# RoPE half-swap in the attention prologue: ScalarE partition-shift copies replaced by DMAs on the Activation queue, with the shared semaphore rescaled

A Trainium2 kernel in raw Bass, reviewed for correctness before it was run.

## The reference

~~~python
import jax, jax.numpy as jnp
from jax import lax
import numpy as np
D_MODEL = 1024
BATCH = 1
SEQ = 512
DEPTH = 2
CHUNK = 64
N_META = 16
WINDOW = 128
WINDOW_CHUNKS = WINDOW // CHUNK
HEAD_DIM = 64
ATTN_WIDTH = D_MODEL // 2
N_Q_HEADS = ATTN_WIDTH // HEAD_DIM
N_KV_HEADS = max(1, N_Q_HEADS // 4)
GQA_GROUP = N_Q_HEADS // N_KV_HEADS
KV_WIDTH = N_KV_HEADS * HEAD_DIM
ROPE_THETA = 10000.0
POOL_WIDTH = D_MODEL - ATTN_WIDTH
POOL_SIZES = (2, 4, 8, 16)
N_POOL_GROUPS = len(POOL_SIZES)
POOL_GROUP = POOL_WIDTH // N_POOL_GROUPS
IN_WIDTH = ATTN_WIDTH + 2 * KV_WIDTH + POOL_WIDTH
MIX_WIDTH = ATTN_WIDTH + POOL_WIDTH
D_FF = ((8 * D_MODEL // 3 + 127) // 128) * 128
CONV_WIDTH = 3
EPS = 1e-6
NEG_INF = -1e30
kernel_name = "hymba_swa_sink_pool_convffn"
def rms_norm(x, g):
    xf = x.astype(jnp.float32)
    y = xf * lax.rsqrt(jnp.mean(xf * xf, axis=-1, keepdims=True) + EPS)
    return (y * g.astype(jnp.float32)).astype(x.dtype)
def rope_tables(length):
    inv = 1.0 / (ROPE_THETA ** (jnp.arange(0, HEAD_DIM, 2, dtype=jnp.float32) / HEAD_DIM))
    ang = jnp.arange(length, dtype=jnp.float32)[:, None] * inv[None, :]
    return jnp.cos(ang), jnp.sin(ang)
def apply_rope(x, cos, sin):
    xf = x.astype(jnp.float32)
    x1, x2 = jnp.split(xf, 2, axis=-1)
    c = cos[None, :, None, :]
    s = sin[None, :, None, :]
    return jnp.concatenate([x1 * c - x2 * s, x2 * c + x1 * s], axis=-1).astype(x.dtype)
def sink_softmax(s, sink):
    sk = sink.astype(jnp.float32)[..., None]
    m = jnp.maximum(jnp.max(s, axis=-1, keepdims=True), sk)
    p = jnp.exp(s - m)
    return p / (jnp.sum(p, axis=-1, keepdims=True) + jnp.exp(sk - m))
def window_stack(t, n_chunks):
    tp = jnp.pad(t, ((0, 0), (WINDOW_CHUNKS - 1, 0), (0, 0), (0, 0), (0, 0)))
    return jnp.concatenate([tp[:, i:i + n_chunks] for i in range(WINDOW_CHUNKS)], axis=2)
def sliding_sink_attention(q, k, v, sinks):
    B, L = q.shape[:2]
    nc = (L - N_META) // CHUNK
    sk = sinks.reshape(N_KV_HEADS, GQA_GROUP)
    km, vm = k[:, :N_META], v[:, :N_META]
    qm = q[:, :N_META].reshape(B, N_META, N_KV_HEADS, GQA_GROUP, HEAD_DIM)
    s_m = jnp.einsum('bqkgd,bmkd->bqkgm', qm, km, preferred_element_type=jnp.float32)
    p_m = sink_softmax(s_m, sk).astype(v.dtype)
    o_m = jnp.einsum('bqkgm,bmkd->bqkgd', p_m, vm).reshape(B, N_META, N_Q_HEADS * HEAD_DIM)
    qr = q[:, N_META:].reshape(B, nc, CHUNK, N_KV_HEADS, GQA_GROUP, HEAD_DIM)
    kr = k[:, N_META:].reshape(B, nc, CHUNK, N_KV_HEADS, HEAD_DIM)
    vr = v[:, N_META:].reshape(B, nc, CHUNK, N_KV_HEADS, HEAD_DIM)
    kw = window_stack(kr, nc)
    vw = window_stack(vr, nc)
    s_meta = jnp.einsum('bcqkgd,bmkd->bcqkgm', qr, km, preferred_element_type=jnp.float32)
    s_win = jnp.einsum('bcqkgd,bcnkd->bcqkgn', qr, kw, preferred_element_type=jnp.float32)
    chunk_idx = jnp.arange(nc)[:, None]
    back = jnp.repeat(jnp.arange(WINDOW_CHUNKS - 1, -1, -1), CHUNK)[None, :]
    valid = (chunk_idx - back) >= 0
    s_win = jnp.where(valid[None, :, None, None, None, :], s_win, NEG_INF)
    p = sink_softmax(jnp.concatenate([s_meta, s_win], axis=-1), sk).astype(v.dtype)
    o_r = (jnp.einsum('bcqkgm,bmkd->bcqkgd', p[..., :N_META], vm)
           + jnp.einsum('bcqkgn,bcnkd->bcqkgd', p[..., N_META:], vw))
    o_r = o_r.reshape(B, nc * CHUNK, N_Q_HEADS * HEAD_DIM)
    return jnp.concatenate([o_m, o_r], axis=1)
def multiscale_pool(u, w_pool, scale):
    B, L = u.shape[:2]
    uf = u.astype(jnp.float32).reshape(B, L, N_POOL_GROUPS, POOL_GROUP)
    cs = jnp.cumsum(uf, axis=1)
    t = jnp.arange(L)
    outs = []
    for gi, w in enumerate(POOL_SIZES):
        c = cs[:, :, gi]
        prev = jnp.pad(c, ((0, 0), (w, 0), (0, 0)))[:, :L]
        cnt = jnp.minimum(t + 1, w).astype(jnp.float32)[None, :, None]
        outs.append((c - prev) / cnt - uf[:, :, gi])
    pooled = jnp.stack(outs, axis=2).astype(u.dtype)
    y = jnp.einsum('blgc,gcd->blgd', pooled, w_pool).reshape(B, L, POOL_WIDTH)
    return y * scale
def causal_dwconv(h, w, b):
    L = h.shape[1]
    hp = jnp.pad(h, ((0, 0), (CONV_WIDTH - 1, 0), (0, 0)))
    y = b
    for i in range(CONV_WIDTH):
        y = y + hp[:, i:i + L] * w[i]
    return y
def setup_inputs(seed: int = 0) -> dict:
    key = jax.random.key(seed)
    ks = jax.random.split(key, 17)
    def nrm(k, shape, scale):
        return scale * jax.random.normal(k, shape, jnp.float32)
    return {
        "x": nrm(ks[0], (BATCH, SEQ, D_MODEL), 1.0),
        "meta_tokens": nrm(ks[1], (N_META, D_MODEL), 1.0),
        "attn_norm_g": 1.0 + nrm(ks[2], (DEPTH, D_MODEL), 0.02),
        "w_in": nrm(ks[3], (DEPTH, D_MODEL, IN_WIDTH), D_MODEL ** -0.5),
        "q_norm_g": 1.0 + nrm(ks[4], (DEPTH, HEAD_DIM), 0.02),
        "k_norm_g": 1.0 + nrm(ks[5], (DEPTH, HEAD_DIM), 0.02),
        "sinks": nrm(ks[6], (DEPTH, N_Q_HEADS), 0.5),
        "w_pool": nrm(ks[7], (DEPTH, N_POOL_GROUPS, POOL_GROUP, POOL_GROUP), POOL_GROUP ** -0.5),
        "pool_scale": 1.0 + nrm(ks[8], (DEPTH, POOL_WIDTH), 0.02),
        "w_out": nrm(ks[9], (DEPTH, MIX_WIDTH, D_MODEL), MIX_WIDTH ** -0.5),
        "ffn_norm_g": 1.0 + nrm(ks[10], (DEPTH, D_MODEL), 0.02),
        "w_gate": nrm(ks[11], (DEPTH, D_MODEL, D_FF), D_MODEL ** -0.5),
        "w_up": nrm(ks[12], (DEPTH, D_MODEL, D_FF), D_MODEL ** -0.5),
        "conv_w": nrm(ks[13], (DEPTH, CONV_WIDTH, D_FF), CONV_WIDTH ** -0.5),
        "conv_b": nrm(ks[14], (DEPTH, D_FF), 0.01),
        "w_down": nrm(ks[15], (DEPTH, D_FF, D_MODEL), D_FF ** -0.5),
    }
def reference(x, meta_tokens, attn_norm_g, w_in, q_norm_g, k_norm_g, sinks, w_pool,
              pool_scale, w_out, ffn_norm_g, w_gate, w_up, conv_w, conv_b, w_down):
    B = x.shape[0]
    meta = jnp.broadcast_to(meta_tokens.astype(x.dtype)[None], (B, N_META, x.shape[-1]))
    h = jnp.concatenate([meta, x], axis=1)
    L = h.shape[1]
    cos, sin = rope_tables(L)
    q_scale = HEAD_DIM ** -0.5
    splits = [ATTN_WIDTH, ATTN_WIDTH + KV_WIDTH, ATTN_WIDTH + 2 * KV_WIDTH]
    for l in range(DEPTH):
        xn = rms_norm(h, attn_norm_g[l])
        proj = xn @ w_in[l]
        q, k, v, u = jnp.split(proj, splits, axis=-1)
        q = q.reshape(B, L, N_Q_HEADS, HEAD_DIM)
        k = k.reshape(B, L, N_KV_HEADS, HEAD_DIM)
        v = v.reshape(B, L, N_KV_HEADS, HEAD_DIM)
        q = apply_rope(rms_norm(q, q_norm_g[l]), cos, sin) * q_scale
        k = apply_rope(rms_norm(k, k_norm_g[l]), cos, sin)
        attn = sliding_sink_attention(q, k, v, sinks[l])
        pool = multiscale_pool(u, w_pool[l], pool_scale[l])
        h = h + jnp.concatenate([attn, pool], axis=-1) @ w_out[l]
        xn = rms_norm(h, ffn_norm_g[l])
        g = causal_dwconv(xn @ w_gate[l], conv_w[l], conv_b[l])
        h = h + (jax.nn.gelu(g, approximate=False) * (xn @ w_up[l])) @ w_down[l]
    return h[:, N_META:]
_drawn_inputs = setup_inputs
def setup_inputs(seed=0):
    import zlib
    import numpy as np
    out = dict(_drawn_inputs(seed))
    spreads = {}
    factors = {'attn_norm_g': 3.397,
     'q_norm_g': 8.0,
     'k_norm_g': 8.0,
     'sinks': 8.0,
     'pool_scale': 3.806,
     'ffn_norm_g': 2.938,
     'conv_b': 8.0}
    for name, (base, spread) in spreads.items():
        noise = np.random.default_rng([zlib.crc32(name.encode()), seed]).standard_normal(out[name].shape)
        drawn = base * np.exp(spread * noise) if base else spread * noise
        out[name] = __import__('jax').numpy.asarray(drawn.astype(out[name].dtype))
    for name, factor in factors.items():
        out[name] = (out[name] * factor).astype(out[name].dtype)
    return out
~~~

## The kernel before

This version passed the check below.

Parts that the change does not touch are left out, as marked.

~~~python
import concourse.bass as bass
from concourse import mybir
from contextlib import ExitStack
D_MODEL, SEQ, DEPTH = 1024, 512, 2
CHUNK, N_META, HEAD_DIM = 64, 16, 64
N_Q_HEADS, N_KV_HEADS = 8, 2
ATTN_WIDTH = N_Q_HEADS * HEAD_DIM
KV_WIDTH = N_KV_HEADS * HEAD_DIM
POOL_WIDTH = D_MODEL - ATTN_WIDTH
POOL_SIZES = (2, 4, 8, 16)
IN_WIDTH = ATTN_WIDTH + 2 * KV_WIDTH + POOL_WIDTH
D_FF = ((8 * D_MODEL // 3 + 127) // 128) * 128
EPS = 1e-6
ROPE_THETA = 10000.0
P = 128
L = N_META + SEQ
HALF = L // 2
TAIL0 = N_META - 4
TAIL_HALF = (L - TAIL0) // 2
KT = D_MODEL // P
FT = D_FF // P
FI = FT // 2
UC = 2 * P
PAD = max(POOL_SIZES)
NCH = SEQ // CHUNK
NB = NCH + 1
NKEY = N_META + 2 * CHUNK
NWIN = NCH - 1
META_ROWS = P // 4
U_KV, U_Q, U_U23, U_U01, U_POOL, U_OUT = 0, 1, 3, 4, 5, 6
U_FFN = U_OUT + D_MODEL // UC
CHUNKS = [(0, 4), (4, 8), (8, FI)]
PLAN = [("plain", u) for u in range(U_FFN)]
# ... lines 34 to 36 left out
UNITS = len(PLAN)
UNIT_OF = {item: u for u, item in enumerate(PLAN)}
DOWNS = 8
REST0, REST1 = CHUNKS[2]
PRODUCTS = {"P1": (0, 0, (0, 0), ((0, 0),)), "P2": (0, 1, (0, 1), ((0, 0),)), "P3": (2, 2, (1, 0), ((0, 1),)),
            "P4": (3, 6, (1, 1), ((1, 0),)), "P5": (1, 3, (1, 0), ((1, 1),)), "P6": (1, 4, (0, 0), ((0, 1),)),
            "P7": (2, 5, (0, 0), ((1, 0), (1, 1)))}
W_OF = {"P1": ("ext", 0), "P2": ("ext", 1), "P4": ("ext", 2), "P5": ("base", 0), "P6": ("base", 1), "P3": ("base", 2),
        "P7": ("base", 3)}
ORDER = ("P1", "P5", "P2", "P6", "P3", "P4", "P7")
FIRST_ORDER = ("P1", "P2", "P5", "P4", "P6", "P3", "P7")
R_AG, R_FG, R_PS, R_CW = 0, KT, 2 * KT, 2 * KT + 4
R_CB = R_CW + 3 * FT
R_QG, R_KG = R_CB + FT, R_CB + FT + 1
NPAR = R_KG + 1
C_ID, C_BLK, C_ONE, C_CNT, C_COS, C_SIN = 0, P, 2 * P, 3 * P, 3 * P + 4 * PAD, 3 * P + 4 * PAD + L
NCONST = C_SIN + L
FILL = [("u2a", KT), ("u2b", KT), ("u1a", KT), ("m3a", 1), ("m3b", 1), ("u1b", KT), ("u0a", KT), ("u0b", KT), ("m2a",
        1), ("m2b", 1), ("m1a", 1), ("m1b", 1), ("m0a", 1), ("m0b", 1)]
FILL_ROWS = [(name, k) for name, rows in FILL for k in range(rows)]
OUT_PARTS = [(0, (7, 6), (0, 1)), (0, (0, 1, 2, 3), (0,)), (1, (7, 6), (0, 1)), (1, (0, 1, 2, 3), (0,)), (0, (5,), (0, 1)),
             (1, (5,), (0, 1)), (0, (4,), (0, 1)), (1, (4,), (0, 1)), (0, (0, 1, 2, 3), (1,)), (1, (0, 1, 2, 3), (1,))]
class Psum:
    PROLOGUE = [2, 2, 1, 1, 1, 1]
# ... lines 61 to 81 left out
def build_trunk(nc, x, meta_tokens, attn_norm_g, w_in, q_norm_g, k_norm_g, sinks, w_pool, pool_scale,
                w_out, ffn_norm_g, w_gate, w_up, conv_w, conv_b, w_down, const, out):
    f32, f32r = mybir.dt.float32, mybir.dt.float32r
    ALU, ACT, AX = mybir.AluOpType, mybir.ActivationFunctionType, mybir.AxisListType
    ps = Psum()
    with ExitStack() as ctx:
        def sb(stack, name, shape, dt=f32):
            return stack.enter_context(nc.sbuf_tensor(name, shape, dt))
        def sem(name):
            return ctx.enter_context(nc.semaphore(name))
# ... lines 92 to 112 left out
        with ExitStack() as sc:
# ... lines 114 to 128 left out
            q_scale = sb(sc, "q_scale", [P, NB, 2, N_KV_HEADS])
            sine = v_T[:]
            rot_c = sb(sc, "rot_c", [P, L])
            rot_s = [sb(sc, "rot_s", [P, L]), sumsq]
            k_win = sb(sc, "k_win", [P, N_KV_HEADS, NWIN, NKEY])
            probs = sb(sc, "probs", [P, 2, 4, NKEY])
# ... lines 135 to 162 left out
        slot = [ctx.enter_context(nc.psum_tensor(f"slot{s}", [P, 2, 512], f32)) for s in range(4)]
# ... lines 164 to 203 left out
        sine_ready = sem("sine_ready")
        rots_ready = sem("rots_ready")
        q_ready = sem("q_ready")
        rotc_ready = sem("rotc_ready")
# ... lines 208 to 227 left out
        X_SLOT, X_FILL = (2, 3, 0, 1), (1, 1, 2, 1)
        ROTATED = ["q0", "k", "q1", "q2", "q3"]
        GROUPS = (3, 2, 1, 0)
        HALF_TILES = [(g, half) for g in GROUPS[1:] for half in range(2)]
# ... lines 232 to 347 left out
        BLOCKS = [(0, N_META), (N_META, N_META + CHUNK)] + [(N_META + c * CHUNK, NKEY) for c in range(1, NCH)]
# ... lines 349 to 855 left out
            def last_tile(e, rows, dst, tokens):
                for k in rows:
                    for w, a in ((w_hi, m_rest[0]), (w_hi, m_rest[1]), (w_lo, m_rest[0])):
                        ins = nc.tensor.matmul(dst, w[unit % 2][:, k, e * P:(e + 1) * P], a[:, k, tokens],
                                               start=k == 0 and w is w_hi and a is m_rest[0], stop=k == n - 1 and w is w_lo)
                return ins
            pe.wait_ge(lo_split[unit % 2], slot_turn(last, unit) + 2)
            s = open_slot("down6", last)
            last_tile(0, range(n), slot[s][:, 0, 0:SEQ], slice(N_META, L)).then_inc(filled[s], 1)
            for k in (4, 5):
                pe.wait_ge(evac[ps.slot(f"down{k}")], ps.before(f"down{k}", last) + 1)
            for t in range(SEQ // P):
                pe.wait_ge(y_first, t + 1)
                turned(t, (4, 5), slot[t][:, 1, 0:2 * P])
            s = open_slot("down7", last)
            last_tile(1, range(n), slot[s][:, 0, 0:SEQ // 2], slice(N_META, N_META + SEQ // 2)).then_inc(filled[s], 1)
            pe.wait_ge(evac[ps.slot("down6")], ps.before("down6", last) + 1)
            for t in range(SEQ // P):
                turned(t, (6,), slot[t][:, 1, 2 * P:3 * P]).then_inc(yt_most, 1)
            end = slot[ps.slot("down4")][:, 0, 0:SEQ // 2]
            last_tile(1, range(n - 2), end, slice(N_META + SEQ // 2, L))
            pe.wait_ge(evac[ps.slot("down7")], ps.before("down7", last) + 1)
            for t in range(2):
                ins = turned(t, (7,), slot[ps.slot("down5")][:, 0, t * P:(t + 1) * P])
            ins.then_inc(yt_ends[0], 1)
            last_tile(1, range(n - 2, n), end, slice(N_META + SEQ // 2, L)).then_inc(tail_filled, 1)
            pe.wait_ge(tail_added, 1)
            for t in range(2, 4):
                ins = turned(t, (7,), slot[ps.slot("down6")][:, 0, (t - 2) * P:(t - 1) * P])
            ins.then_inc(yt_ends[1], 1)
        @block.gpsimd
        def _(pool):
            for src, r in ((q_norm_g, R_QG), (k_norm_g, R_KG)):
                for half in range(2):
                    pool.dma_start(par_in[r:r + 1, :, half * HEAD_DIM:(half + 1) * HEAD_DIM],
                                   src.rearrange("(a l) d -> a l d", a=1)).then_inc(qk_loaded, 16)
            for l in range(DEPTH):
                for jp in range(2):
                    pool.dma_start(sink_in[jp * 64:(jp + 1) * 64, l],
                                   sinks[l].rearrange("(kv jp j) -> jp kv j", jp=2, j=2)[jp]
                                   .partition_broadcast(64)).then_inc(sink_loaded, 16)
            pool.wait_ge(const_loaded, 16)
            for l in range(DEPTH):
                if l == 0:
                    pool.wait_ge(prep_ready, 1)
                pool.wait_ge(filled[ps.slot("k")], ps.before("k", l) + 1)
                pads = Chain(pool, pool_run, l, 1)
                nc.gpsimd.memset(u_sb[:, :, 0:PAD], 0.0)
                nc.gpsimd.memset(run_a[:, 0:PAD], 0.0)
                nc.gpsimd.memset(v_meta[:], 0.0).then_inc(vmeta_zero, 1)
                nc.gpsimd.memset(probs_pad[:], 0.0).then_inc(probs_zero, 1)
                pads.link(nc.gpsimd.memset(run_b[:, 0:PAD], 0.0))
                steps = Chain(pool, pool_rot, l, 10 + 4)
                def rotated(n):
                    name = ROTATED[n]
                    if n > 0:
                        pool.wait_ge(*rotated_before(l, n))
                    if name == "k":
                        pool.wait_ge(headn_ready, l + 1)
                        nc.gpsimd.tensor_tensor(rot_c[:], k_dup[:, 0], cos, ALU.mult).then_inc(rotc_ready, 1)
                        return
                    j = int(name[1])
                    pool.wait_ge(evac[ps.slot(name)], ps.before(name, l) + 1)
                    pool.wait_ge(qtab_ready, l + 1)
                    steps.link(nc.gpsimd.tensor_tensor(rot_c[:], head[:, j % 2], q_cos, ALU.mult))
                    pool.wait_ge(rots_ready, l * 5 + (n + 1))
                    kv, cols = j // 2, slice(j % 2 * CHUNK, (j % 2 + 1) * CHUNK)
                    chunks = [r[:, N_META:].rearrange("p (b q) -> p b q", q=CHUNK) for r in (rot_c, rot_s[n % 2])]
                    nc.gpsimd.tensor_tensor(q_rot[:, kv, 0, cols], rot_c[:, 0:CHUNK], rot_s[n % 2][:, 0:CHUNK], ALU.add)
                    nc.gpsimd.tensor_tensor(q_rot[:, kv, 1:, cols], *chunks, ALU.add).then_inc(q_ready, 1)
                def group(n):
                    g = GROUPS[n]
                    name = f"u{g}b" if n else "u3"
                    pool.wait_ge(evac[ps.slot(name)], ps.before(name, l) + 1)
                    if n > 0:
                        pool.wait_ge(pooled_ready, l * 4 + n)
                    src, step = u_sb[:, n % 2], 1
                    for m in range(g + 1):
                        dst = (run_a, run_b)[(m + g) % 2]
                        steps.link(nc.gpsimd.tensor_tensor(dst[:, PAD:], src[:, PAD:],
                                                           src[:, PAD - step:PAD + L - step], ALU.add))
                        src, step = dst[:, :], step * 2
                    nc.gpsimd.tensor_tensor(run_a[:, PAD:2 * PAD], run_a[:, PAD:2 * PAD], pool_fix[:, g],
                                            ALU.mult).then_inc(run_ready, 1)
                for n in range(5):
                    rotated(n)
                for n in range(4):
                    group(n)
                steps.close()
                t0 = N_META if l + 1 == DEPTH else 0
                for i in range(FI):
                    for c in range(2):
                        if is_last(i):
                            continue
                        u = ps.slot(f"up{c}")
                        pool.wait_ge(gelu_ready, l * FT + i * 2 + (c + 1))
                        pool.wait_ge(evac[u], ps.before(f"up{c}", l, i) + 1)
                        nc.gpsimd.tensor_tensor(up[c][:, t0:], up[c][:, t0:], conv[c][:, t0:], ALU.mult)\
                          .then_inc(m_ready, 1)
        @block.scalar
        def _(act):
            act.dma_start(meta_in[:], meta_tokens).then_inc(meta_loaded, 16)
            by_row = "l (r p) -> r l p"
            act.dma_start(par_in[R_AG:R_AG + KT], attn_norm_g.rearrange(by_row, p=P)).then_inc(gain_loaded, 16)
            for src, r, n in ((ffn_norm_g, R_FG, KT), (pool_scale, R_PS, 4),
                              (conv_b, R_CB, FT), (conv_w[:, 0], R_CW, FT), (conv_w[:, 1], R_CW + FT, FT),
                              (conv_w[:, 2], R_CW + 2 * FT, FT)):
                act.dma_start(par_in[r:r + n], src.rearrange(by_row, p=P)).then_inc(par_loaded, 16)
            def gain_hi(l, row, k):
                nc.scalar.activation(x_hi[:, k], h[:, k], ACT.Copy, scale=par_all[:, l, row + k:row + k + 1])\
                  .then_inc(xhi_ready, 1)
            def square(l, norm, k):
                if k >= 2:
                    act.wait_ge(*norm_added(l, norm, max(1, k - 2)))
                nc.scalar.activation(sq[:, k % 2], h[:, k], ACT.Square).then_inc(sq_ready, 1)
            def next_norm(l, j):
                for k in (2 * j, 2 * j + 1):
                    act.wait_ge(evac[ps.slot(f"down{k}")], ps.before(f"down{k}", l) + 1)
                    gain_hi(l + 1, R_AG, k)
                    square(l + 1, 0, k)
            def copy_tile(t):
                s = X_SLOT[t]
                act.wait_ge(filled[s], X_FILL[t])
                cols = slice(N_META + t * P, N_META + (t + 1) * P)
                nc.scalar.activation(h[:, 0:4, cols], slot[s][:, 0].rearrange("p (k c) -> p k c", k=4), ACT.Copy)\
                  .then_inc(h_copied, 1)
            def gain_half(half, k, semaphore):
                cols = slice(half * HALF, (half + 1) * HALF)
                nc.scalar.activation(x_hi[:, k, cols], h[:, k, cols], ACT.Copy, scale=par_all[:, 0, R_AG + k:R_AG + k + 1])\
                  .then_inc(semaphore, 1)
            copy_tile(0)
            copy_tile(1)
            act.wait_ge(h_copied, 2)
            act.wait_ge(evac[0], 1)
            for t in range(2):
                act.wait_ge(evac[X_SLOT[t]], X_FILL[t])
            for k in range(2):
                gain_half(0, k, xhi_first)
            act.wait_ge(kraw_loaded, 16)
            nc.scalar.activation(w_hi[0][:, :, 0:P], raw[0][:, :, 0:P], ACT.Copy).then_inc(khi_split, 1)
            for k in range(2, KT):
                gain_half(0, k, xhi_first)
            copy_tile(2)
            act.wait_ge(raw_loaded[0], 32)
            nc.scalar.activation(w_hi[0][:, :, P:UC], raw[0][:, :, P:UC], ACT.Copy).then_inc(hi_split[0], 1)
            copy_tile(3)
            act.wait_ge(h_copied, SEQ // P)
            for t in range(2, SEQ // P):
                act.wait_ge(evac[X_SLOT[t]], X_FILL[t])
            for k in range(KT):
                gain_half(1, k, xhi_ready)
            act.wait_ge(raw_loaded[1], 32)
            nc.scalar.activation(w_hi[1][:, :, 0:P], raw[1][:, :, 0:P], ACT.Copy).then_inc(q0hi_split, 1)
            for k in range(KT):
                square(0, 0, k)
            nc.scalar.activation(w_hi[1][:, :, P:UC], raw[1][:, :, P:UC], ACT.Copy).then_inc(hi_split[1], 1)
            act.wait_ge(eps_ready, 1)
            nc.scalar.activation(log_eps[:], eps[:], ACT.Ln)
            for l in range(DEPTH):
                par = par_all[:, l]
                roots = Chain(act, act_log, l, 2)
                def root(name, dst):
                    s = ps.slot(name)
                    act.wait_ge(filled[s], ps.before(name, l) + 1)
                    roots.link(nc.scalar.activation(tok(ms_work[:]), halves(s), ACT.Ln, bias=eps[:]))
                    nc.scalar.activation(dst, ms_work[:], ACT.Exp, scale=-0.5).then_inc(evac[s], 1)
                def q_squares(j):
                    name = f"q{j}"
                    act.wait_ge(evac[ps.slot(name)], ps.before(name, l) + 1)
                    if j == 2:
                        act.wait_ge(filled[ps.slot("qn0")], ps.before("qn0", l) + 1)
                    cols = slice(j % 2 * CHUNK, (j % 2 + 1) * CHUNK)
                    nc.scalar.activation(head_sq[:, 0, cols], head[:, j % 2, 0:CHUNK], ACT.Square)
                    nc.scalar.activation(head_sq[:, 1:, cols],
                                         head[:, j % 2, N_META:].rearrange("p (b q) -> p b q", q=CHUNK), ACT.Square)\
                      .then_inc(headsq_ready, 1)
                def q_rms(kv):
                    s = ps.slot(f"qn{kv}")
                    act.wait_ge(filled[s], ps.before(f"qn{kv}", l) + 1)
                    nc.scalar.activation(q_scale[:, :, :, kv], slot[s][:, 0, 0:2 * NB].rearrange("p (b j) -> p b j", j=2),
                                         ACT.Sqrt, bias=eps[:]).then_inc(evac[s], 1)
                def shift(n):
                    act.wait_ge(sine_ready, l * 5 + (n + 1))
                    if n > 1:
                        act.wait_ge(*rotated_before(l, n - 1))
                    for to, fr in ((0, 32), (32, 0), (64, 96), (96, 64)):
                        ins = nc.scalar.activation(rot_s[n % 2][to:to + 32], sine[fr:fr + 32], ACT.Copy)
                    ins.then_inc(rots_ready, 1)
                def pooled_hi(n):
                    act.wait_ge(pooled_ready, l * 4 + (n + 1))
                    if n >= 2:
                        name = half_name("m", GROUPS[n - 2], 1)
                        act.wait_ge(filled[ps.slot(name)], ps.before(name, l) + 1)
                    nc.scalar.activation(pool_hi[:, n % 2], pooled[:, n % 2], ACT.Copy).then_inc(phi_ready, 1)
                def pool_map_hi(n, half):
                    g = GROUPS[n]
                    name = half_name("m", g, half)
                    s = ps.slot(name)
                    act.wait_ge(filled[s], ps.before(name, l) + 1)
                    nc.scalar.activation(mix_hi[:, 4 + g, half * HALF:(half + 1) * HALF], area[s], ACT.Copy,
                                         scale=par[:, R_PS + g:R_PS + g + 1]).then_inc(maphi_ready, 1)
                def out_split_hi(a, b, semaphore):
                    s = U_OUT % 2
                    act.wait_ge(*last_user_done(l, U_OUT))
                    act.wait_ge(raw_loaded[s], load_turn(l, U_OUT) * 32 + 32)
                    nc.scalar.activation(w_hi[s][:, a:b], raw[s][:, a:b], ACT.Copy).then_inc(semaphore, 1)
                root("attn_norm", rinv[:])
                split_hi(act, l, 2)
                act.wait_ge(evac[ps.slot("k")], ps.before("k", l) + 1)
                nc.scalar.activation(head_sq[:].rearrange("p b q -> p (b q)")[:, 0:L], k_dup[:, 0], ACT.Square)\
                  .then_inc(headsq_ready, 1)
                if l == 0:
                    act.wait_ge(prep_ready, 1)
                    act.wait_ge(const_loaded, 16)
                nc.scalar.activation(q_sin, sin, ACT.Copy, scale=par[:, R_QG:R_QG + 1])
                nc.scalar.activation(q_cos, cos, ACT.Copy, scale=par[:, R_QG:R_QG + 1]).then_inc(qtab_ready, 1)
                s = ps.slot("v_T")
                act.wait_ge(filled[s], ps.before("v_T", l) + 1)
                flat = slot[s][:].rearrange("p a t -> p (a t)")
                act.wait_ge(vmeta_zero, l + 1)
                for t in range(4):
                    j2, kv = divmod(t, 2)
                    nc.scalar.activation(v_meta[t * META_ROWS:t * META_ROWS + N_META, kv,
                                                j2 * HEAD_DIM:(j2 + 1) * HEAD_DIM],
                                         flat[0:N_META, NWIN * P + kv * HEAD_DIM:NWIN * P + (kv + 1) * HEAD_DIM],
                                         ACT.Copy)
                nc.scalar.activation(v_win[:, 0:4].rearrange("p w d -> p (w d)"), flat[:, 0:4 * P], ACT.Copy)
                nc.scalar.activation(v_win[:, 4:NWIN].rearrange("p w d -> p (w d)"), flat[:, 4 * P:NWIN * P],
                                     ACT.Copy).then_inc(evac[s], 1)
                s = ps.slot("k_sq")
                act.wait_ge(filled[s], ps.before("k_sq", l) + 1)
                nc.scalar.activation(tok(ms_work[:]), halves(s), ACT.Sqrt, bias=eps[:]).then_inc(evac[s], 1)
                q_squares(0)
                shift(0)
                split_hi(act, l, 3)
                shift(1)
                q_squares(1)
                shift(2)
                def key_windows():
                    act.wait_ge(k_ready, l + 1)
                    for kv in range(N_KV_HEADS):
                        nc.scalar.activation(k_win[:, kv, :, 0:N_META],
                                             k_dup[:, kv, 0:N_META].unsqueeze(1).broadcast_to([P, NWIN, N_META]), ACT.Copy)
                        keys = k_dup[:, kv, N_META:]
                        windows = bass.AP(keys.tensor, keys.offset, [list(keys.ap[0]), [CHUNK, NWIN], [1, 2 * CHUNK]])
                        ins = nc.scalar.activation(k_win[:, kv, :, N_META:], windows, ACT.Copy)
                    ins.then_inc(kwin_ready, 1)
                def exps(b):
                    nk, s, y = BLOCKS[b][1], ps.slot(f"scores{b}"), b % 2
                    act.wait_ge(nm_steps, 3 * (l * NB + b) + 3)
                    if b >= 2:
                        old = f"probs_T{b - 2}"
                        act.wait_ge(filled[ps.slot(old)], ps.before(old, l) + 1)
# ... lines 1109 to 1274 left out
        def _(dve):
# ... lines 1276 to 1295 left out
                ins.then_inc(sq_added, 1)
            def copy_tile(t):
                s = X_SLOT[t]
                dve.wait_ge(filled[s], X_FILL[t])
                cols = slice(N_META + t * P, N_META + (t + 1) * P)
                nc.vector.tensor_copy(h[:, 4:8, cols], slot[s][:, 1].rearrange("p (k c) -> p k c", k=4))\
                  .then_inc(evac[s], 1)
            def gain_half(half, k, hi_done, semaphore):
                cols = slice(half * HALF, (half + 1) * HALF)
                dve.wait_ge(hi_done, k + 1)
                nc.vector.scalar_tensor_tensor(x_lo[:, k, cols], h[:, k, cols], par_all[:, 0, R_AG + k:R_AG + k + 1],
                                               x_hi[:, k, cols].bitcast(f32), ALU.mult, ALU.subtract)\
                  .then_inc(semaphore, 1)
            dve.wait_ge(filled[0], 1)
            nc.vector.tensor_copy(h[:, :, 0:N_META], slot[0][:, 0, 0:KT * N_META].rearrange("p (k t) -> p k t", k=KT))
            nc.vector.tensor_copy(par_all[:, :, 0:KT], slot[0][:, 1, 0:DEPTH * KT].rearrange("p (l r) -> p l r", l=DEPTH))\
              .then_inc(evac[0], 1)
            copy_tile(0)
            copy_tile(1)
            for k in range(2):
                gain_half(0, k, xhi_first, xlo_first)
            dve.wait_ge(khi_split, 1)
            nc.vector.tensor_tensor(w_lo[0][:, :, 0:P], raw[0][:, :, 0:P], w_hi[0][:, :, 0:P].bitcast(f32),
                                    ALU.subtract).then_inc(klo_split, 1)
            for k in range(2, 4):
                gain_half(0, k, xhi_first, xlo_first)
            copy_tile(2)
            for k in range(4, KT):
                gain_half(0, k, xhi_first, xlo_first)
            copy_tile(3)
            dve.wait_ge(hi_split[0], 1)
            nc.vector.tensor_tensor(w_lo[0][:, :, P:UC], raw[0][:, :, P:UC], w_hi[0][:, :, P:UC].bitcast(f32),
                                    ALU.subtract).then_inc(lo_split[0], 1)
            for k in range(KT):
                gain_half(1, k, xhi_ready, xlo_ready)
            dve.wait_ge(q0hi_split, 1)
            nc.vector.tensor_tensor(w_lo[1][:, :, 0:P], raw[1][:, :, 0:P], w_hi[1][:, :, 0:P].bitcast(f32),
                                    ALU.subtract).then_inc(q0lo_split, 1)
            dve.wait_ge(filled[1], 2)
            nc.vector.tensor_copy(par_all[:, :, KT:], slot[1][:, 1, 0:DEPTH * NPAR]
                                  .rearrange("p (l r) -> p l r", l=DEPTH)[:, :, KT:]).then_inc(evac[1], 1)
            for k in range(KT):
                add_square(0, 0, k)
            dve.wait_ge(hi_split[1], 1)
            nc.vector.tensor_tensor(w_lo[1][:, :, P:UC], raw[1][:, :, P:UC], w_hi[1][:, :, P:UC].bitcast(f32),
                                    ALU.subtract).then_inc(lo_split[1], 1)
            nc.vector.tensor_scalar(par_all[:, :, R_QG:R_QG + 1], par_all[:, :, R_QG:R_QG + 1],
                                    float(HEAD_DIM) ** -0.5, None, ALU.mult).then_inc(prep_ready, 1)
            dve.wait_ge(const_loaded, 16)
            for l in range(DEPTH):
                par, nsink = par_all[:, l], sink_all[:, l]
                def inverse_rms_ready(name):
                    dve.wait_ge(evac[ps.slot(name)], ps.before(name, l) + 1)
                def scaled(name, dst, turn=0):
                    s = ps.slot(name)
                    dve.wait_ge(filled[s], ps.before(name, l, turn) + 1)
                    nc.vector.tensor_tensor(tok(dst), halves(s), tok(rinv[:]), ALU.mult).then_inc(evac[s], 1)
                def q_tile(j):
                    if j >= 2:
                        dve.wait_ge(q_ready, l * 4 + (j - 1))
                    scaled(f"q{j}", head[:, j % 2])
                rot = Chain(dve, dve_rot, l, 2)
                def sine_part(n):
                    name = ROTATED[n]
                    if n > 0:
                        dve.wait_ge(rots_ready, l * 5 + n)
                    if name == "k":
                        dve.wait_ge(headn_ready, l + 1)
                        nc.vector.tensor_tensor(sine, k_dup[:, 0], sin, ALU.mult).then_inc(sine_ready, 1)
                        return
                    dve.wait_ge(evac[ps.slot(name)], ps.before(name, l) + 1)
                    nc.vector.tensor_tensor(sine, head[:, int(name[1]) % 2], q_sin, ALU.mult).then_inc(sine_ready, 1)
                def pooled_tile(n):
                    dve.wait_ge(run_ready, l * 4 + (n + 1))
                    if n >= 2:
                        dve.wait_ge(plo_ready, l * 4 + (n - 1))
                    nc.vector.scalar_tensor_tensor(pooled[:, n % 2], run_a[:, PAD:], 1.0 / POOL_SIZES[GROUPS[n]],
                                                   u_sb[:, n % 2, PAD:], ALU.mult, ALU.subtract)\
                      .then_inc(pooled_ready, 1)
                def pooled_lo(n):
                    dve.wait_ge(phi_ready, l * 4 + (n + 1))
                    nc.vector.tensor_tensor(pool_lo[:, n % 2], pooled[:, n % 2], pool_hi[:, n % 2].bitcast(f32),
                                            ALU.subtract).then_inc(plo_ready, 1)
                inverse_rms_ready("attn_norm")
                scaled("k", k_dup[:, 0])
                scaled("v", v_T[:])
                q_tile(0)
                split_lo(dve, l, 2)
                dve.wait_ge(qtab_ready, l + 1)
                dve.wait_ge(evac[ps.slot("v_T")], ps.before("v_T", l) + 1)
                sine_part(0)
                dve.wait_ge(evac[ps.slot("k_sq")], ps.before("k_sq", l) + 1)
                rot.link(nc.vector.reciprocal(ms_work[:], ms_work[:]))
                nc.vector.scalar_tensor_tensor(k_dup[:, 0], k_dup[:, 0], par[:, R_KG:R_KG + 1], ms_work[:],
                                               ALU.mult, ALU.mult).then_inc(headn_ready, 1)
                sine_part(1)
                q_tile(1)
                split_lo(dve, l, 3)
                sine_part(2)
                dve.wait_ge(rotc_ready, l + 1)
                dve.wait_ge(rots_ready, l * 5 + 2)
                for kv in range(N_KV_HEADS):
                    src = slice(kv * HEAD_DIM, (kv + 1) * HEAD_DIM)
                    for half in range(2):
                        ins = nc.vector.tensor_tensor(k_dup[half * HEAD_DIM:(half + 1) * HEAD_DIM, kv],
                                                      rot_c[src], rot_s[1][src], ALU.add)
                ins.then_inc(k_ready, 1)
                for j in (2, 3):
                    q_tile(j)
                    sine_part(j + 1)
                if l == 0:
                    dve.wait_ge(sink_loaded, 16 * 2 * DEPTH)
                    nc.vector.tensor_scalar(sink_all[:].rearrange("p l (j kv) -> p l j kv", j=2),
                                            sink_in[:].rearrange("p l kv j -> p l j kv"), -1.0, None, ALU.mult)\
                      .then_inc(dve_par, 1)
                dve.wait_ge(dve_par, 1)
                def q_scales():
                    for kv in range(2):
                        dve.wait_ge(evac[ps.slot(f"qn{kv}")], ps.before(f"qn{kv}", l) + 1)
                    rot.link(nc.vector.reciprocal(q_scale[:], q_scale[:]))
                    rot.close()
                def u_half(i):
                    (g, half), n = HALF_TILES[i], 1 + i // 2
                    h0, name = half * HALF, half_name("u", g, half)
                    s = ps.slot(name)
                    if n >= 2 and half == 0:
                        dve.wait_ge(pooled_ready, l * 4 + (n - 1))
                    dve.wait_ge(filled[s], ps.before(name, l) + 1)
                    nc.vector.tensor_tensor(u_sb[:, n % 2, PAD + h0:PAD + h0 + HALF], area[s], rinv[:, h0:h0 + HALF],
                                            ALU.mult).then_inc(evac[s], 1)
                def pool_map_lo(n, half):
                    g = GROUPS[n]
                    s, cols = ps.slot(half_name("m", g, half)), slice(half * HALF, (half + 1) * HALF)
                    dve.wait_ge(maphi_ready, l * 8 + (2 * n + half + 1))
                    nc.vector.scalar_tensor_tensor(mix_lo[:, 4 + g, cols], area[s], par[:, R_PS + g:R_PS + g + 1],
                                                   mix_hi[:, 4 + g, cols].bitcast(f32), ALU.mult, ALU.subtract)\
                      .then_inc(evac[s], 1)
                def out_split_lo(a, b, hi_done, semaphore):
                    s = U_OUT % 2
                    dve.wait_ge(*hi_done)
                    nc.vector.tensor_tensor(w_lo[s][:, a:b], raw[s][:, a:b], w_hi[s][:, a:b].bitcast(f32), ALU.subtract)\
                      .then_inc(semaphore, 1)
                ch = Chain(dve, nm_steps, l, 3 * NB)
                div = Chain(dve, rden_steps, l, 2 * NB)
                def row_maxima(b):
                    nk, s, y = BLOCKS[b][1], ps.slot(f"scores{b}"), b % 2
                    dve.wait_ge(filled[s], ps.before(f"scores{b}", l) + 1)
                    view = slot[s][:, :, 0:2 * nk].rearrange("p a (t k) -> p a t k", t=2)
                    ch.link(nc.vector.tensor_reduce(nmax[:, y].rearrange("p (a t) -> p a t", a=2), view, op=ALU.max,
                                                    axis=AX.X, negate=True))
                    ch.link(nc.vector.tensor_tensor(nmax[:, y], nmax[:, y],
                                                    q_scale[:, b].rearrange("p j kv -> p (j kv)"), ALU.mult))
                    ch.link(nc.vector.tensor_tensor(nm[:, y], nmax[:, y], nsink, ALU.min))
                    nc.vector.tensor_tensor(sink_arg[:, y], nm[:, y], nsink, ALU.subtract).then_inc(sink_ready, 1)
                def divide(b):
                    nk, s, y = BLOCKS[b][1], ps.slot(f"scores{b}"), b % 2
                    dve.wait_ge(evac[s], ps.before(f"scores{b}", l) + 1)
                    div.link(nc.vector.tensor_tensor(den[:, y], row_sum[:, y], sink_exp[:, y], ALU.add))
                    div.link(nc.vector.reciprocal(rden[:, y], den[:, y]))
                    if b == 0:
                        dve.wait_ge(probs_zero, l + 1)
                    ins = nc.vector.tensor_tensor(probs_pad[:, y].rearrange("p (t m) -> p t m", t=4)[:, :, 0:N_META],
                                                  probs[:, y, :, 0:N_META],
                                                  rden[:, y].unsqueeze(2).broadcast_to([P, 4, N_META]), ALU.mult)
                    if nk > N_META:
                        ins = nc.vector.tensor_tensor(probs[:, y, :, N_META:nk], probs[:, y, :, N_META:nk],
# ... lines 1462 to 1762 left out
_INS = ["x", "meta_tokens", "attn_norm_g", "w_in", "q_norm_g", "k_norm_g", "sinks", "w_pool", "pool_scale",
        "w_out", "ffn_norm_g", "w_gate", "w_up", "conv_w", "conv_b", "w_down"]
def kernel(**inputs):
# ... lines 1766 to 1770 left out
    for name in _INS:
        a = _np.ascontiguousarray(inputs[name])
        arrays[f"in_{name}"] = a
        args.append(nc.dram_tensor(f"in_{name}", a.shape, mybir.dt.from_np(a.dtype), kind="ExternalInput").ap())
    table = constant_table()
    arrays["const_table"] = table
    args.append(nc.dram_tensor("const_table", table.shape, mybir.dt.float32, kind="ExternalInput").ap())
    args.append(nc.dram_tensor("out", (1, SEQ, D_MODEL), mybir.dt.float32, kind="ExternalOutput").ap())
# ... lines 1779 to 1782 left out
~~~

## The change

The rotary embedding needs the sine product moved between 32-partition blocks of each head. The change takes that move off ScalarE: `shift(n)` now issues four SBUF-to-SBUF DMAs from the Activation queue, so the engine is free for squares, weight splits and exponentials. Each DMA adds 16 to `rots_ready`, so one shift is worth 64 and every wait on it in GpSimd and VectorE is scaled by 64. Values and the order of tiles are meant to stay the same.

~~~diff
--- before.py
+++ after.py
@@ -917,9 +917,9 @@
                     j = int(name[1])
                     pool.wait_ge(evac[ps.slot(name)], ps.before(name, l) + 1)
                     pool.wait_ge(qtab_ready, l + 1)
                     steps.link(nc.gpsimd.tensor_tensor(rot_c[:], head[:, j % 2], q_cos, ALU.mult))
-                    pool.wait_ge(rots_ready, l * 5 + (n + 1))
+                    pool.wait_ge(rots_ready, 64 * (l * 5 + (n + 1)))
                     kv, cols = j // 2, slice(j % 2 * CHUNK, (j % 2 + 1) * CHUNK)
                     chunks = [r[:, N_META:].rearrange("p (b q) -> p b q", q=CHUNK) for r in (rot_c, rot_s[n % 2])]
                     nc.gpsimd.tensor_tensor(q_rot[:, kv, 0, cols], rot_c[:, 0:CHUNK], rot_s[n % 2][:, 0:CHUNK], ALU.add)
                     nc.gpsimd.tensor_tensor(q_rot[:, kv, 1:, cols], *chunks, ALU.add).then_inc(q_ready, 1)
@@ -1038,10 +1038,9 @@
                     act.wait_ge(sine_ready, l * 5 + (n + 1))
                     if n > 1:
                         act.wait_ge(*rotated_before(l, n - 1))
                     for to, fr in ((0, 32), (32, 0), (64, 96), (96, 64)):
-                        ins = nc.scalar.activation(rot_s[n % 2][to:to + 32], sine[fr:fr + 32], ACT.Copy)
-                    ins.then_inc(rots_ready, 1)
+                        act.dma_start(rot_s[n % 2][to:to + 32], sine[fr:fr + 32]).then_inc(rots_ready, 16)
                 def pooled_hi(n):
                     act.wait_ge(pooled_ready, l * 4 + (n + 1))
                     if n >= 2:
                         name = half_name("m", GROUPS[n - 2], 1)
@@ -1357,9 +1356,9 @@
                 rot = Chain(dve, dve_rot, l, 2)
                 def sine_part(n):
                     name = ROTATED[n]
                     if n > 0:
-                        dve.wait_ge(rots_ready, l * 5 + n)
+                        dve.wait_ge(rots_ready, 64 * (l * 5 + n))
                     if name == "k":
                         dve.wait_ge(headn_ready, l + 1)
                         nc.vector.tensor_tensor(sine, k_dup[:, 0], sin, ALU.mult).then_inc(sine_ready, 1)
                         return
@@ -1392,9 +1391,9 @@
                 q_tile(1)
                 split_lo(dve, l, 3)
                 sine_part(2)
                 dve.wait_ge(rotc_ready, l + 1)
-                dve.wait_ge(rots_ready, l * 5 + 2)
+                dve.wait_ge(rots_ready, 64 * (l * 5 + 2))
                 for kv in range(N_KV_HEADS):
                     src = slice(kv * HEAD_DIM, (kv + 1) * HEAD_DIM)
                     for half in range(2):
                         ins = nc.vector.tensor_tensor(k_dup[half * HEAD_DIM:(half + 1) * HEAD_DIM, kv],
~~~

## The check

The check is the build for the chip, then a run in the instruction-level simulator with its race detector on. The run must end, and the outputs must be finite and agree with the reference within bounds. The ways it can end:

A. it passes
B. a data race: two accesses to the same memory (SBUF, PSUM or DRAM) that nothing orders, a PSUM bank conflict among them
C. a semaphore race: a wait that different increments can meet, or an increment or clear that is not ordered with a wait and can change what the wait sees
D. deadlock or hang: instructions wait on each other for ever, whether the build finds the cycle, the simulator stops, or the run times out
E. NaN or inf turns up in an output or on the way
F. wrong values: finite, but they differ from the reference by more than the check allows
G. a read of memory that was never written or still holds another tile's data, or an access out of bounds
H. the build refuses the kernel: no space, an operand or instruction that the hardware rules do not allow, or a check of the builder such as low-precision accumulation
I. the chip stops the program with an error

## The review, before the run

**Counts.** Each shift gives 4 × 16 = 64. Five shifts over two layers reach 640. The three changed waits become `64 * (l * 5 + (n + 1))`, `64 * (l * 5 + n)` and `64 * (l * 5 + 2)`, all on shift boundaries. `raw_loaded` already uses multiples of 32, and `par_loaded` already collects several DMAs.

**Can a later shift fill an earlier count?** `shift(n+1)` waits for `sine_ready`, which `sine_part(n+1)` raises only after waiting for all 64 of shift n. So one shift is in flight at a time. Across layers, GpSimd's wait for 320 leads through `q_ready` to the scores and the next layer. Safe.

**`sine` (= `v_T`).** VectorE writes it, the DMA reads it after `sine_ready`, and the next write waits for the full 64. Safe.

**`rot_s`.** Shift n overwrites the buffer of tile n-2. The wait on `rotated_before(l, n - 1)` is unchanged and covers its reader. `rot_s[1]` is `sumsq`; `root("attn_norm", ...)` has already waited for the matmul that reads it. Safe.

**Operands.** 32 rows of 528 fp32, partitions in dim 0, contiguous rows. VectorE's readers of float32r tensors use `.bitcast(f32)` here; readers of `rot_s` do not, so both ends look like plain fp32 and no cast is asked of the hardware queue. The copy is bit-exact, and all 128 partitions are written.

**What `rots_ready` used to prove besides the copy.** Before, the increment came from a ScalarE instruction, so it also showed that every earlier ScalarE instruction had finished. A DMA's increment shows only that the sequencer had issued those of them that ScalarE had not waited for or drained. The Trainium skill's "PSUM — Partial Sum Buffer" page makes the same distinction: the sequencer waits for earlier engine instructions to be dispatched, not completed. The kernel itself takes this seriously: `act.wait_ge(h_copied, 2)` waits for ScalarE's own copies.

Who leaned on that? `head[:, j % 2]` has three readers: VectorE's sine product, GpSimd's cosine product and ScalarE's `q_squares(j)`. `q_tile(j)` overwrites it for j >= 2 behind only `dve.wait_ge(q_ready, l * 4 + (j - 1))` and the `filled` wait. `q_ready` comes from GpSimd, which knew about ScalarE's read only through `rots_ready`.

- j = 2: the read is `q_squares(0)`. ScalarE later runs `split_hi(act, l, 3)`, and VectorE's `split_lo(dve, l, 3)` consumes it before `q_tile(2)`. This is still ordered.
- j = 3: the read is `q_squares(1)`, issued directly before `shift(2)`. The old chain was `q_squares(1)`, `shift(2)`, `rots_ready`, `rotated(2)`, `q_ready` = 4l+2, `q_tile(3)`. With the DMA, its first link proves nothing about completion. Split 3 precedes `q_squares(1)`, so it does not help. `shift(2)`'s own waits concern sine tile 2 and tile 0, not this read.

One path could remain: `headsq_ready` to TensorE's `qn0` to `filled` for `q3`. It holds only if TensorE issues `qn0` before `q3`. That order is not shown. `q2` and `q3` share unit 2, whose weights are split early, while `qn0` must wait for both query tiles to be squared. Projecting `q3` first is the natural schedule, and then ScalarE's read of `head[:, 1]` and VectorE's write are unordered.

In time the DMA would probably outlast the square, so values would look right; a detector that follows ordering would still report it. The missing remedy would be a VectorE wait on `headsq_ready` before `q_tile(3)`.

**Deadlock.** No wait edge is added; the DMAs depend only on waits that existed before.

Least trust: `head[:, 1]` between `q_squares(1)` and `q_tile(3)`.

Chances: A 36%, B 52%, C 3%, D 2%, E 1%, F 2%, G 1%, H 3%, I 0%.

Forecast: B.

## The result

The version failed with a data race.

~~~text
RaceCondition: Single-core race (core 0)
WRITE(head) without proper synchronization with prior op READ(head) which is Activation instruction #66, but this WRITE is only synchronized with Activation instructions through #61.
Prior Instruction I-9285 : ACT Activation wait:S[evac0]>=4 out=[dt.float32@head_sq_set+64:[[1152, 128], [1, 64]]] in=[dt.float32@head_set+528:[[1056, 128], [1, 64]], 0, 1, 0] func=ActivationFunctionType.Square 
Current Instruction I-10721 : DVE TensorTensor wait:S[filled3]>=4 out=[dt.float32@head_set+528:[[1056, 128], [1, 528]]] in=[dt.float32@slot3_set:[[1024, 128], [512, 2], [1, 264]], dt.float32@rinv_set:[[528, 128], [1, 528]]] op=AluOpType.mult  update:S[evac3]++1
~~~

## The repair

A later version passed the same check. Against the failing version:

~~~diff
--- before.py
+++ after.py
@@ -1346,18 +1346,19 @@
                 def inverse_rms_ready(name):
                     dve.wait_ge(evac[ps.slot(name)], ps.before(name, l) + 1)
                 def scaled(name, dst, turn=0):
                     s = ps.slot(name)
                     dve.wait_ge(filled[s], ps.before(name, l, turn) + 1)
                     nc.vector.tensor_tensor(tok(dst), halves(s), tok(rinv[:]), ALU.mult).then_inc(evac[s], 1)
                 def q_tile(j):
                     if j >= 2:
                         dve.wait_ge(q_ready, l * 4 + (j - 1))
+                        dve.wait_ge(headsq_ready, l * 5 + j)
                     scaled(f"q{j}", head[:, j % 2])
                 rot = Chain(dve, dve_rot, l, 2)
                 def sine_part(n):
                     name = ROTATED[n]
                     if n > 0:
                         dve.wait_ge(rots_ready, 64 * (l * 5 + n))
                     if name == "k":
                         dve.wait_ge(headn_ready, l + 1)
                         nc.vector.tensor_tensor(sine, k_dup[:, 0], sin, ALU.mult).then_inc(sine_ready, 1)
~~~

## Why

**The fault.** `shift(n)` used to end with `ins.then_inc(rots_ready, 1)`, an increment carried by a ScalarE activation. ScalarE runs its queue in order, so that increment also showed that ScalarE's earlier activations were done. After the change the increment comes from `act.dma_start(...).then_inc(rots_ready, 16)`. The full 64 shows that the shift's four DMAs have landed and says nothing about an activation queued before them whose completion ScalarE had not waited for.

One reader of `head[:, 1]` was protected only by the old meaning. In ScalarE's code the order is `q_squares(1)`, then `shift(2)`. The old chain ran:

- `q_squares(1)` reads `head[:, 1]`;
- `shift(2)` raises `rots_ready`;
- GpSimd's `rotated(2)`, which is tile `q1`, waits for it and raises `q_ready` to `l * 4 + 2`;
- VectorE's `q_tile(3)` waits for that value and overwrites `head[:, 1]`.

The change cuts the step from `q_squares(1)` to `shift(2)`.

**The message.** The read starts at `head_set+528`, which is `head[:, 1]`, covers 64 columns and writes `head_sq_set+64`. That is the first `Square` of `q_squares(j)` for an odd j. The write covers the same buffer with 528 columns and takes its data from `slot3`, while the read's wait is on `evac0`. The two are therefore different tiles.

The numbers fit layer 0. Count ScalarE's instructions from 1, DMA starts included, with each `split_hi` as one instruction (its body is left out above):

- 8 opening DMAs and 33 activations through `log_eps` give 41.
- `root` takes it to 43, `split_hi(act, l, 2)` is 44, and the `k_dup` square is 45.
- The two `q` tables are 46 and 47, the `v` copies 48 to 53, and the `k_sq` root 54.
- `q_squares(0)` is 55 and 56, and `shift(0)` is 57 to 60.
- `split_hi(act, l, 3)` is 61, `shift(1)` is 62 to 65, and `q_squares(1)` is 66 and 67.

So #66 is the read in `q_squares(1)`. The "#61" up to which the write is ordered is `split_hi(act, l, 3)`, which VectorE learns of through `split_lo(dve, l, 3)`. The message also settles that `filled` for `q3` carries no order from the squares through `qn0`.

**The repair.** One line matters: `dve.wait_ge(headsq_ready, l * 5 + j)` in `q_tile`. The factor 5 fits five raises of `headsq_ready` per layer: once for `k`, then once for each of the four query tiles (the calls for `q2` and `q3` are left out above). For j = 3 the wait is `l * 5 + 3`, which is the `k` square plus `q_squares(0)` and `q_squares(1)`. That increment sits on the second `Square` of the reader itself, so the overwrite now follows the read. This is a cure, not a way to quiet the detector.

For j = 2 the same line waits for `q_squares(0)`. By the count above, that read (55 and 56) already lay before #61, so it was not part of this race. Whether a wait for j = 3 alone would pass was not run.

The repair adds no increment. It closes no cycle, as the passing run shows: the wait of `q_squares(1)` itself is for `q1`'s evacuation, which VectorE performs earlier in `q_tile(1)`, and `shift(1)` before it waits for `sine_part(1)`, which is earlier still. The DMAs and the waits scaled by 64 remain as they were in a version that passes, so neither the copies nor the counts are wrong in themselves.

**Not settled.** The evidence does not show whether the simulated values were wrong, or whether the DMAs saved any time.

## On a chip

The missing order is real on a chip: the DMA's increment proves nothing about the queued `Square`, so a late read would take `q3` data into the mean square of `q1`. By the Trainium skill's timings, about 2 µs fixed for a DMA against about 0.24 µs and 0.61 µs for the two squares, the read would be expected to finish first, so visible harm is possible but unlikely. This rests on the code and the "ScalarE: Activation LUTs" and "DMA: Bandwidth & Descriptors" pages; nothing was run on a chip.

## The review in hindsight

The review was right, in letter and in place. The deciding step was to ask what `rots_ready` had proved besides the copy: "Before, the increment came from a ScalarE instruction, so it also showed that every earlier ScalarE instruction had finished." It then listed the three readers of `head[:, j % 2]` and followed each overwrite back.

The split between j = 2 and j = 3 held up. "Split 3 precedes `q_squares(1)`, so it does not help" matches the message, where order reaches only #61, which the count makes `split_hi(act, l, 3)`. The one open path, through `qn0` to `filled` for `q3`, was named as not shown and judged unlikely to exist; the message confirms that it orders nothing here.

The remedy it named, "a VectorE wait on `headsq_ready` before `q_tile(3)`", is the repair's line. No real flaw in the argument shows.

## What to carry to other kernels

When work moves from an engine's instruction to a DMA on the same queue, the completion increment stops vouching for the engine's earlier instructions that the engine had not itself waited for or drained. Rescaled counts and unchanged data do not show that the order survived. For every wait downstream of the moved increment, list which earlier reads and writes of that engine relied on it, and follow buffer reuse across several engines. Where only the old increment covered a reader, make the overwriter wait on a semaphore that the reader itself raises.
